# A change to a kernel

A Trainium2 kernel in raw Bass. Each change is traced through the code before it is run; then its result is given, and at the end why.

## The inputs

From the reference program:

~~~python
D_MODEL = 2048
BATCH = 1
SEQ = 256
DEPTH = 1
DEC_BATCH = 1
DEC_SEQ = 32
PAST_LEN = 256
CHUNK = 64
Q_BLOCK = 128
ROPE_THETA = 500000.0
EPS = 1e-6
A_HEADS = 8
A_KV_HEADS = 2
A_HEAD_DIM = 128
A_ROT = A_HEAD_DIM // 4
A_WIDTH = A_HEADS * A_HEAD_DIM
IDX_HEADS = 16
IDX_DIM = 64
IDX_ROT = IDX_DIM // 4
TOPK_MAX = 256
B_HEADS = 8
Q_LORA = 512
KV_LORA = 512
NOPE_DIM = 128
ROPE_DIM = 64
V_DIM = 128
B_WIDTH = B_HEADS * V_DIM
SPLIT_SIZES = (A_WIDTH, A_KV_HEADS * A_HEAD_DIM, A_KV_HEADS * A_HEAD_DIM, A_WIDTH,
               IDX_HEADS * IDX_DIM, IDX_DIM, IDX_HEADS,
               Q_LORA, KV_LORA, ROPE_DIM, B_WIDTH, 2 * D_MODEL)
PROJ_WIDTH = sum(SPLIT_SIZES)
kernel_name = 'dsa_mla_gated_hybrid_stream_step'
_drawn_inputs = setup_inputs
def setup_inputs(seed: int = 0) -> dict:
    key = jax.random.key(seed)
    ks = jax.random.split(key, 20)
    f32 = jnp.float32
    nrm = lambda k, shape, s: jax.random.normal(k, shape, f32) * s
    return {
        'x_prompt': nrm(ks[0], (BATCH, SEQ, D_MODEL), 1.0),
        'x_sample': nrm(ks[1], (DEC_BATCH, DEC_SEQ, D_MODEL), 1.0),
        'cache_a_k': nrm(ks[2], (DEPTH, DEC_BATCH, PAST_LEN, A_KV_HEADS, A_HEAD_DIM), 1.0),
        'cache_a_v': nrm(ks[3], (DEPTH, DEC_BATCH, PAST_LEN, A_KV_HEADS, A_HEAD_DIM), 1.0),
        'cache_idx_k': nrm(ks[4], (DEPTH, DEC_BATCH, PAST_LEN, IDX_DIM), 1.0),
        'cache_mla_ckv': nrm(ks[5], (DEPTH, DEC_BATCH, PAST_LEN, KV_LORA), 1.0),
        'cache_mla_krope': nrm(ks[6], (DEPTH, DEC_BATCH, PAST_LEN, ROPE_DIM), 1.0),
        'norm_g': 1.0 + nrm(ks[7], (DEPTH, D_MODEL), 0.01),
        'w_in': nrm(ks[8], (DEPTH, D_MODEL, PROJ_WIDTH), D_MODEL ** -0.5),
        'w_uq': nrm(ks[9], (DEPTH, Q_LORA, B_HEADS, NOPE_DIM + ROPE_DIM), Q_LORA ** -0.5),
        'q_norm_g': 1.0 + nrm(ks[10], (DEPTH, Q_LORA), 0.01),
        'kv_norm_g': 1.0 + nrm(ks[11], (DEPTH, KV_LORA), 0.01),
        'w_uk': nrm(ks[12], (DEPTH, KV_LORA, B_HEADS, NOPE_DIM), KV_LORA ** -0.5),
        'w_uv': nrm(ks[13], (DEPTH, KV_LORA, B_HEADS, V_DIM), KV_LORA ** -0.5),
        'w_o_a': nrm(ks[14], (DEPTH, A_WIDTH, D_MODEL), A_WIDTH ** -0.5),
        'w_o_b': nrm(ks[15], (DEPTH, B_WIDTH, D_MODEL), B_WIDTH ** -0.5),
        'w_out': nrm(ks[16], (DEPTH, D_MODEL, D_MODEL), D_MODEL ** -0.5),
        'final_g': 1.0 + nrm(ks[17], (D_MODEL,), 0.01),
    }
def setup_inputs(seed=0):
    import zlib
    import numpy as np
    out = dict(_drawn_inputs(seed))
    spreads = {}
    factors = {'cache_mla_krope': 3.687,
     'norm_g': 5.558,
     'q_norm_g': 8.0,
     'kv_norm_g': 5.511,
     'final_g': 5.651}
    for name, (base, spread) in spreads.items():
        noise = np.random.default_rng([zlib.crc32(name.encode()), seed]).standard_normal(out[name].shape)
        drawn = base * np.exp(spread * noise) if base else spread * noise
        out[name] = __import__('jax').numpy.asarray(drawn.astype(out[name].dtype))
    for name, factor in factors.items():
        out[name] = (out[name] * factor).astype(out[name].dtype)
    return out
~~~

## The kernel

This version passes the check below. Parts that the changes do not touch are left out, as marked.

~~~python
from contextlib import ExitStack
import numpy as np
import concourse.bass as bass
from concourse import mybir
F32 = mybir.dt.float32
F32R = mybir.dt.float32r
ALU = mybir.AluOpType
ACT = mybir.ActivationFunctionType
AX_X = mybir.AxisListType.X
P = 128
D_MODEL = 2048
SEQ, DEC, PAST = 256, 32, 256
NTOK = DEC + SEQ
NKEY = PAST + NTOK
CHUNK = 64
EPS = 1e-6
ROPE_THETA = 500000.0
A_HEADS, A_KV, A_DIM = 8, 2, 128
GRP = A_HEADS // A_KV
IDX_HEADS, IDX_DIM = 16, 64
B_HEADS, NOPE, ROPE = 8, 128, 64
LORA = 512
KD = D_MODEL // P
KL = LORA // P
KH = KD // 2
TOPK_PROMPT = SEQ // 4
TOPK_SAMPLE = (PAST + DEC) // 4
NEG = -1e30
TAKEN = -3e38
A_SCALE = A_DIM ** -0.5
B_SCALE = (NOPE + ROPE) ** -0.5
COL_AQ, COL_AK, COL_AV, COL_AGATE, COL_IQ, COL_IK, COL_IW, COL_CQ, COL_CKV, COL_KR, COL_BGATE, COL_MG, PROJ = (
    0, 1024, 1280, 1536, 2560, 3584, 3648, 3664, 4176, 4688, 4752, 5776, 9872)
TOK = [(0, DEC), (DEC, P), (DEC + P, P)]
NEW = PAST
PROMPT = PAST + DEC
LAG = 4
SPLIT_AT = {3: 1, KD // 2 + LAG: 2}
DVE_LAST, ACT_LAST = (1, 0), 2
RAW = 4
G_SMALL, G_IQ, G_AK, G_AV, G_CQ, G_AQ, G_FILL_A, G_FILL_B, G_MG, G_GATE, G_END = 0, 1, 5, 6, 7, 11, 15, 19, 23, 31, 39
STEP_AK = 2 * G_AK
STEP_CQ = 2 * G_CQ
STEP_FILL_A = 2 * G_FILL_A
STEP_UQ = 2 * G_FILL_B
STEP_UK = STEP_UQ + 4
STEP_UV = STEP_UK + 2
STEP_FILL_B = STEP_UV + 2
LATE = STEP_FILL_B - STEP_UQ
STEP_MG = STEP_FILL_B + 8
STEP_GATE = STEP_MG + 16
STEP_Y = STEP_GATE + 16
STEP_OUT = STEP_Y + 16
def steps_of(group):
    return 2 * group + (LATE if group >= G_FILL_B else 0)
def merge_tile(group):
    return {G_FILL_A: 8, G_FILL_B: 0, G_MG: 16}[max(g for g in (G_FILL_A, G_FILL_B, G_MG) if g <= group)] \
        + 2 * (group - max(g for g in (G_FILL_A, G_FILL_B, G_MG) if g <= group))
class Tally:
    def __init__(self, sem):
        self.sem, self.n, self.it, self.per = sem, 0, None, 0
    def add(self, ins):
        ins.then_inc(self.sem, 1)
        self.n += 1
        return self.now()
    def now(self):
        return self.n if self.it is None else self.it * self.per + self.n
    def enter(self, it, per):
        self.it, self.per, self.start = it, per, self.n
    def leave(self, turns):
        assert self.n - self.start == self.per, (self.n - self.start, self.per)
        self.n, self.it = self.start + self.per * turns, None
def attention_units():
    units = []
    for g in range(A_KV):
        units.append(("A", 0, g))
        units += [("A", kind, h) for h in range(GRP * g, GRP * g + GRP) for kind in (1, 2)]
    for g in range(2):
        units.append(("B", 0, g))
        units += [("B", kind, h) for h in range(4 * g, 4 * g + 4) for kind in (1, 2)]
    return units
HALF_TILE = KH
FILLING = 4 * 4 * HALF_TILE
def filling(turn, units, filled):
    left = FILLING - filled
    return range(filled + turn * left // (units + 1), filled + (turn + 1) * left // (units + 1)) if turn >= 0 else ()
UNITS = attention_units()
N_A = sum(u[0] == "A" for u in UNITS)
KEYS = [(0, PAST + DEC), (PROMPT, P), (PROMPT, 2 * P)]
KEY_TILES = [[(0, P, 0), (P, P, 1), (2 * P, DEC, 2)], [(0, P, 3)], [(0, P, 3), (P, P, 4)]]
V_TILES = [0, P, NEW, PROMPT, PROMPT + P]
def indexer_units():
    return [(tt, tuple(range(h, h + n))) for tt, n in ((1, 4), (2, 2), (0, 1)) for h in range(0, IDX_HEADS, n)]
IDX_UNITS = indexer_units()
IDX_PIECES = 8
FILLED_A = 14
def units_after(piece):
    turns = IDX_PIECES - 1
    return range((piece - 1) * len(IDX_UNITS) // turns, piece * len(IDX_UNITS) // turns) if piece else ()
def rotated_before(group):
    return group - (G_AQ - G_AV if group >= G_AQ else 0)
def roped_by(group):
    return rotated_before(group) + 2
SWAP_16 = [(i + 16) % 32 for i in range(32)]
SWAP_8 = [(i + 8) % 16 if i < 16 else i for i in range(32)]
def hybrid_layer(nc, d):
    def rows(ap, k):
        return ap.rearrange("(k p) n -> p k n", p=P)
# ... lines 109 to 116 left out
    with ctx:
        def sem(name):
            return ctx.enter_context(nc.semaphore(name))
        def at(name, shape, offset, dtype=F32):
            t = nc.alloc_sbuf_tensor_at(name, shape, dtype, offset=offset)
            end = offset + 4 * int(np.prod(shape[1:]))
            assert end <= nc.sbuf_usable_end, (name, end)
            return t, end
        def row(start, *parts):
            made = []
            for name, shape, *dtype in parts:
                t, start = at(name, shape, start, *dtype)
                start = -(-start // 32) * 32
                made.append(t)
            return (*made, start)
# ... lines 132 to 144 left out
        at_f = at_x + 18432
        at_y = at_f + 32 * NTOK
        at_v = at_y + 32 * NTOK + 32 * NKEY + 16 * NTOK
        kr_t, _ = at("kr_t", [P, 2, NKEY], arena)
        x_tok, _ = at("x_tok", [P, 3, D_MODEL], at_y)
        x_sq, dve_sq, diag, d_end = row(at_x, ("x_sq", [P, 2, D_MODEL]), ("dve_sq", [P, D_MODEL]), ("diag", [P, 3, P]))
        assert d_end <= at_y
        probs_a, masked, probs_ta, aq_t, ka_t, va_past, kv_tok, work, at_l = row(
            at_y, ("probs_a", [P, 2, PAST + DEC]), ("masked", [P, 2, PAST + DEC]), ("probs_ta", [P, 2, 3, P]),
            ("aq_t", [P, 8, NTOK]), ("ka_t", [P, A_KV, NKEY]), ("va_past", [P, 2, 256]), ("kv_tok", [P, 3, 512]),
            ("work", [P, 3, PAST + DEC]))
        cq_hi, cq_lo, ckv_tok, iw_tok, top8, ik_tok, kr_tok, _ = row(
            at_l, ("cq_hi", [P, KL, NTOK], F32R), ("cq_lo", [P, KL, NTOK], F32R), ("ckv_tok", [P, 3, LORA]),
            ("iw_tok", [P, 3, IDX_HEADS]), ("top8", [P, 2, 8]), ("ik_tok", [P, 3, P]), ("kr_tok", [P, 3, ROPE]))
        ckv_past, score, s_end = row(at_y, ("ckv_past", [P, 2, LORA]), ("score", [P, 3, PAST + DEC]))
        relu_ring, _ = at("relu_ring", [P, 4, 512], at_l)
        k_past, idx_past, kr_past, _ = row(
            at_l + 32 * NTOK, ("k_past", [P, 2, 256]), ("idx_past", [P, 2, 2 * IDX_DIM]), ("kr_past", [P, 2, 2 * ROPE]))
        iq_t, _ = at("iq_t", [P, 8, NTOK], at_f)
        lora_z, _ = at("lora_z", [P, 2, KL, NTOK], at_f)
        ik_t, ik_z, kr_swap, _ = row(at_x, ("ik_t", [P, 2, NKEY]), ("ik_z", [P, NTOK]), ("kr_swap", [P, NTOK]))
        ckv_hi, ckv_lo, _ = row(at_x, ("ckv_hi", [P, KL, NKEY], F32R), ("ckv_lo", [P, KL, NKEY], F32R))
        probs_b, probs_tb, p_end = row(at_x, ("probs_b", [P, 2, PAST + DEC]), ("probs_tb", [P, 2, 3, P]))
        assert p_end <= at_f - 32 * NTOK
        qn_t, kb_t, qr_z, v_start = row(
            at_y, ("qn_t", [P, 8, NTOK]), ("kb_t", [P, B_HEADS, NKEY]), ("qr_z", [P, 4, NTOK]))
        assert v_start == at_v
        qr_t = qr_z
        vb, _ = at("vb", [P, 5, 1024], at_v)
        qr_swap, _ = at("qr_swap", [P, 4, NTOK], at_l + 32 * NTOK)
        merge_g, _ = at("merge_g", [P, 32, NTOK], at_f - 32 * NTOK)
        og_hi, gate_t, gate_x, y_a, y_b, _ = row(
            at_y + 64 * NTOK, ("og_hi", [P, 16, NTOK], F32R), ("gate_t", [P, 2, 2, NTOK]),
            ("gate_x", [P, 2, 2, NTOK]), ("y_a", [P, 2, NTOK]), ("y_b", [P, 2, NTOK]))
        m_hi, m_lo = x_hi, x_lo
        h_tok, _ = at("h_tok", [P, 3, D_MODEL], at_f - 32 * NTOK)
        final_g, h_stage, h_sum, h_sq, h_ss, _ = row(
            at_y + 64 * NTOK, ("final_g_sb", [P, D_MODEL]), ("h_stage", [P, 2, 2, NTOK]),
            ("h_sum", [P, 2, 3, 256]), ("h_sq", [P, 256]), ("h_ss", [P, 3, 8]))
        ps = ctx.enter_context(nc.psum_tensor("ps", [P, 8, 512], F32))
        def pair(n):
            return ps[:, 2 * (n % 2):2 * (n % 2) + 2, 0:NTOK]
        raw_landed = [sem(f"raw_landed{i}") for i in range(RAW)]
        hi_done, lo_done, step_done = sem("hi_done"), sem("lo_done"), sem("step_done")
        pair_read, stage_used = sem("pair_read"), sem("stage_used")
        x_landed = [sem(f"x_landed{i}") for i in range(3)]
        halves_cleared = sem("halves_cleared")
        rope_landed, lora_g_landed = sem("rope_landed"), sem("lora_g_landed")
        consts_landed, past_landed, va_landed = sem("consts_landed"), sem("past_landed"), sem("va_landed")
        ckv_past_landed, res_landed, fg_landed = sem("ckv_past_landed"), sem("res_landed"), sem("fg_landed")
        ss_done, var_done, root_done, diag_done = (sem(n) for n in ("ss_done", "var_done", "root_done", "diag_done"))
        xt_ready, xhi_done, xlo_done = sem("xt_ready"), sem("xhi_done"), sem("xlo_done")
        small_copied, roped, tr_ready, tr_copied = (sem(n) for n in ("small_copied", "roped", "tr_ready", "tr_copied"))
        iw_scaled = sem("iw_scaled")
        idx_ready, relu_done, idx_added = sem("idx_ready"), sem("relu_done"), sem("idx_added")
        lora_copied, sq_done, sumsq_ready, lat_var_done, lat_root_done, lat_normed = (
            sem(n) for n in ("lora_copied", "sq_done", "sumsq_ready", "lat_var_done", "lat_root_done", "lat_normed"))
        lat_hi, lat_lo, past_lat_ready, past_lat_hi, past_lat_lo, tok_ready, tok_copied = (
            sem(n) for n in ("lat_hi", "lat_lo", "past_lat_ready", "past_lat_hi", "past_lat_lo", "tok_ready",
                             "tok_copied"))
        h_weighted, h_rstd, h_ready_act = sem("h_weighted"), sem("h_rstd"), sem("h_ready_act")
        ones_set, ss_cleared, h_cleared = sem("ones_set"), sem("ss_cleared"), sem("h_cleared")
        scores_ready, scores_read, neg_ready, p_ready, pn_ready = (
            sem(n) for n in ("scores_ready", "scores_read", "neg_ready", "p_ready", "pn_ready"))
        pt_ready, pt_copied, o_ready, o_copied = (sem(n) for n in ("pt_ready", "pt_copied", "o_ready", "o_copied"))
        bias_done = sem("bias_done")
        uq_ready, uq_copied, q_roped = sem("uq_ready"), sem("uq_copied"), sem("q_roped")
        uk_ready, uk_copied, uv_ready, uv_copied = (sem(n) for n in ("uk_ready", "uk_copied", "uv_ready", "uv_copied"))
        gate_ready, gate_used, gated_hi_done, gated_lo_done = (
            sem(n) for n in ("gate_ready", "gate_used", "gated_hi_done", "gated_lo_done"))
        y_ready, y_read, m_done = sem("y_ready"), sem("y_read"), sem("m_done")
        hT_copied, ht_ready, h_added, h_squared, h_ready = (
            sem(n) for n in ("hT_copied", "ht_ready", "h_added", "h_squared", "h_ready"))
        h_var_done, h_root_done = sem("h_var_done"), sem("h_root_done")
        dve_self, act_self = sem("dve_self"), sem("act_self")
        kv_out, ckv_out, y_out = sem("kv_out"), sem("ckv_out"), sem("y_out")
        block = ctx.enter_context(nc.Block())
        def landed(step, it=0):
            return 16 * (step // RAW + 1) + (16 if step % RAW < 2 else 0) + 16 * it
        @block.sync
        def _(sp):
            for tt, (t0, n) in enumerate(TOK):
                src = d["x_sample"] if tt == 0 else d["x_prompt"][t0 - DEC:t0 - DEC + n, :]
                sp.dma_start(x_tok[0:n, tt, :], src).then_inc(x_landed[tt], 16)
            def load(step, src, it=0, part=slice(0, 2048)):
                if step >= RAW:
                    sp.wait_ge(lo_done, step - RAW + 1 + RAW * it)
                dst = raw[:, step % RAW, part].rearrange("p (k n) -> p k n", k=src.shape[1])
                sp.dma_start(dst, src).then_inc(raw_landed[step % RAW], 16)
            def load_w_in(group, turns, col):
                with sp.Fori(0, turns) as it:
                    for j in range(4):
                        load(steps_of(group) + j, w_in[:, KH * (j % 2):KH * (j % 2) + KH,
                                                       bass.ds(it * 512 + (col + 256 * (j // 2)), 256)], it)
            for half in range(2):
                dst = raw[:, half, :].rearrange("p (k n) -> p k n", k=KH)
                for m, col in enumerate((COL_IK, COL_KR)):
                    sp.dma_start(dst[:, :, m * P:(m + 1) * P],
                                 w_in[:, KH * half:KH * half + KH, col:col + P]).then_inc(raw_landed[half], 16)
            for j in range(8):
                col = COL_IQ + 256 * (j // 2)
                load(steps_of(G_IQ) + j, w_in[:, KH * (j % 2):KH * (j % 2) + KH, col:col + 256])
            for j in range(4):
                col = COL_AK + 256 * (j // 2)
                load(STEP_AK + j, w_in[:, KH * (j % 2):KH * (j % 2) + KH, col:col + 256])
            load_w_in(G_CQ, 2, COL_CQ)
            load_w_in(G_AQ, 2, COL_AQ)
            load_w_in(G_FILL_A, 2, COL_MG + P * merge_tile(G_FILL_A))
            for j in range(4):
                load(STEP_UQ + j, w_uq[:, :, 384 * j:384 * j + 384], part=slice(0, 4 * 384))
            for j in range(2):
                load(STEP_UK + j, w_uk[:, :, 512 * j:512 * j + 512])
            for j in range(2):
                load(STEP_UV + j, w_uv[:, :, 512 * j:512 * j + 512])
            load_w_in(G_FILL_B, 2, COL_MG + P * merge_tile(G_FILL_B))
            load_w_in(G_MG, 4, COL_MG + P * merge_tile(G_MG))
            load_w_in(G_GATE, 2, COL_AGATE)
            load_w_in(G_GATE + 4, 2, COL_BGATE)
            with sp.Fori(0, 4) as it:
                for j in range(4):
                    w = (w_oa, w_ob)[j % 2]
                    load(STEP_Y + j, w[:, :, bass.ds(it * 512 + 256 * (j // 2), 256)], it)
            with sp.Fori(0, 4) as it:
                for j in range(4):
                    load(STEP_OUT + j, w_out[:, KH * (j % 2):KH * (j % 2) + KH,
                                             bass.ds(it * 512 + 256 * (j // 2), 256)], it)
            for tt, half, by_act, count in ((1, 0, False, 1), (2, 0, True, 1), (1, 1, False, 2), (2, 1, True, 2),
                                            (0, 0, False, 3), (0, 1, False, 4)):
# ... lines 273 to 282 left out
        def _(pool):
# ... lines 284 to 288 left out
            for b, name in enumerate(("q_norm_g", "kv_norm_g")):
                pool.dma_start(lora_g[:, b, :], d[name]).then_inc(lora_g_landed, 16)
            pool.dma_start(k_past[:], rows(d["cache_a_k"], 2)).then_inc(past_landed, 16)
            for dup in range(2):
# ... lines 293 to 304 left out
                def out(name):
                    return d[name + "_sample"] if tt == 0 else d[name + "_prompt"][t0 - DEC:t0 - DEC + n, :]
# ... lines 307 to 311 left out
            for tt, (t0, n) in enumerate(TOK):
                dst = d["new_ckv_sample"] if tt == 0 else d["new_ckv_prompt"][t0 - DEC:t0 - DEC + n, :]
                pool.dma_start(dst, ckv_tok[0:n, tt, :]).then_inc(ckv_out, 16)
            pool.wait_ge(m_done, 8)
            for tt, (t0, n) in enumerate(TOK):
                src = d["x_sample"] if tt == 0 else d["x_prompt"][t0 - DEC:t0 - DEC + n, :]
# ... lines 318 to 323 left out
        def _(pe):
            def three(out, hi, lo, x_h, x_l, first, last):
                nc.tensor.matmul(out, hi, x_h, start=first, stop=False)
                nc.tensor.matmul(out, hi, x_l, start=False, stop=False)
                return nc.tensor.matmul(out, lo, x_h, start=False, stop=last)
            def weights(step, k):
                cols = 1536 if STEP_UQ <= step < STEP_UK else 2048
                return [w[:, step % 2, 0:cols].rearrange("p (k n) -> p k n", k=k) for w in (w_hi, w_lo)]
            def tile_part(step, group, half, m, ks, x_h, x_l):
                hi, lo = weights(step, KH)
                cols = slice(m * P, (m + 1) * P)
                for k in ks:
                    last = three(pair(group)[:, m, :], hi[:, k, cols], lo[:, k, cols], x_h[:, KH * half + k, :],
                                 x_l[:, KH * half + k, :], half == 0 and k == 0, half == 1 and k == KH - 1)
                return last
            def half_group(step, group, half, x_h, x_l, it=0):
                pe.wait_ge(lo_done, step + 1 + RAW * it)
                tile_part(step, group, half, 0, range(KH), x_h, x_l)
                tile_part(step, group, half, 1, range(KH), x_h, x_l).then_inc(step_done, 1)
# ... lines 343 to 355 left out
            def w_in_group(group, it=0):
                if group >= 2:
                    pe.wait_ge(pair_read, group - 1 + 2 * it)
                for half in range(2):
                    half_group(steps_of(group) + half, group, half, x_hi, x_lo, it)
            def w_in_groups(group, turns):
                with pe.Fori(0, turns) as it:
                    for j in range(2):
                        w_in_group(group + j, it)
# ... lines 365 to 430 left out
            def sums_of_squares(b):
                pe.wait_ge(sq_done, b + 1)
                for k in range(KL):
                    last = nc.tensor.matmul(ps[:, 4 + b, 0:NTOK], ones[:], sq_z[:, k, :], start=k == 0, stop=k == KL - 1)
                last.then_inc(sumsq_ready, 1)
            w_in_group(G_CQ + 1)
            w_in_group(G_CQ + 2)
# ... lines 438 to 450 left out
            for g in range(1, 4):
                w_in_group(G_AQ + g)
            pe.wait_ge(lat_normed, 2 * KL)
            pe.wait_ge(past_lat_lo, 2)
            for tt, (t0, n) in enumerate(TOK):
# ... lines 456 to 473 left out
            def turn_probs(u):
                pe.wait_ge(pn_ready, u + 1)
                if u >= 1:
                    pe.wait_ge(pt_copied, u)
                probs = (probs_a, probs_b)[u >= N_A]
                for j, (off, nk, _) in enumerate(KEY_TILES[UNITS[u][1]]):
                    last = nc.tensor.transpose(ps[0:nk, 6, j * P:(j + 1) * P], probs[:, u % 2, off:off + nk], ident[:])
                last.then_inc(pt_ready, 1)
            def values(u):
# ... lines 483 to 488 left out
                width = P // len(heads)
                probs_t = (probs_ta, probs_tb)[u >= N_A]
                for i, hh in enumerate(heads):
                    for j, (_, nk, t) in enumerate(tiles):
# ... lines 493 to 501 left out
                last.then_inc(o_ready, 1)
            def attention(first, end, group, filled):
                scores(first)
                for u in range(first, end):
                    fill(group, filling(u - first, end - first, filled))
                    if u + 1 < end:
                        scores(u + 1)
                    turn_probs(u)
                    if u > first:
                        values(u - 1)
                fill(group, filling(end - first, end - first, filled))
                values(end - 1)
            fill(G_FILL_A, range(FILLED_A))
            pe.wait_ge(tok_copied, 3)
            pe.wait_ge(roped, roped_by(G_AQ + 3))
            pe.wait_ge(va_landed, 16)
            attention(0, N_A, G_FILL_A, FILLED_A)
            pe.wait_ge(lat_lo, 2)
            pe.wait_ge(pair_read, G_FILL_B - 1)
# ... lines 521 to 575 left out
            pe.wait_ge(uk_copied, B_HEADS)
            attention(N_A, len(UNITS), G_FILL_B, 0)
            w_in_groups(G_MG, 4)
            w_in_groups(G_GATE, 4)
            def branch_out(step, group, b, it=0):
# ... lines 581 to 583 left out
                else:
                    pe.wait_ge(y_read, 2 * group + b - 1 + 4 * it)
                hi, lo = weights(step, KH)
                for m in range(2):
# ... lines 588 to 599 left out
            def out_half(j, half, it=0):
                if isinstance(it, int) and j < 2:
                    if j == 0:
                        pe.wait_ge(m_done, 4 + 4 * half)
                    if half == 0:
                        pe.wait_ge(y_read, 15 + j)
                elif half == 0:
                    pe.wait_ge(hT_copied, j - 1 + 2 * it)
                half_group(STEP_OUT + 2 * j + half, j + 1, half, m_hi, m_lo, it)
            def turn_out(j, it=0):
                pe.wait_ge(hT_copied, j + 1 + 2 * it)
                if not (isinstance(it, int) and j == 0):
                    pe.wait_ge(h_added, 3 * j + 6 * it)
                for tt, (t0, n) in enumerate(TOK):
                    for m in range(2):
                        last = nc.tensor.transpose(ps[0:n, 4 + tt, m * P:(m + 1) * P], h_stage[:, j % 2, m, t0:t0 + n],
                                                   ident[:])
                last.then_inc(ht_ready, 1)
# ... lines 618 to 629 left out
        def _(act):
            def split_hi(step, it=0):
                act.wait_ge(raw_landed[step % RAW], landed(step, it))
                if step >= 2:
                    act.wait_ge(step_done, step - 1 + RAW * it)
                n = 1536 if STEP_UQ <= step < STEP_UK else 2048
                nc.scalar.copy(w_hi[:, step % 2, 0:n], raw[:, step % RAW, 0:n]).then_inc(hi_done, 1)
            def group_ready(group, it=0):
                act.wait_ge(step_done, steps_of(group) + 2 + RAW * it)
# ... lines 639 to 657 left out
            def to_stage(group):
                group_ready(group)
                if group >= G_AQ:
                    act.wait_ge(stage_used, max(rotated_before(group) - 1, G_AK + 1))
                elif group >= 2:
                    act.wait_ge(stage_used, group - 1)
                nc.scalar.copy(z_stage[:, group % 2, :, :], pair(group)).then_inc(pair_read, 1)
# ... lines 665 to 701 left out
            for g in range(G_CQ, G_AQ):
# ... lines 703 to 717 left out
                if g in (G_CQ + 1, G_CQ + 3):
                    act.wait_ge(pair_read, g + 1)
                    if b == 1:
                        act.wait_ge(sumsq_ready, 1)
                    nc.scalar.activation(sq_z[:], lora_z[:, b, :, :], ACT.Square).then_inc(sq_done, 1)
            for g in range(G_AQ, G_FILL_A):
                split_hi(2 * g + 2)
                if g == G_FILL_A - 1:
                    act.wait_ge(lat_normed, 2 * KL)
                    nc.scalar.copy(cq_hi[:], lora_z[:, 0, :, :]).then_inc(lat_hi, 1)
                    nc.scalar.copy(ckv_hi[:, :, NEW:NKEY], lora_z[:, 1, :, :]).then_inc(lat_hi, 1)
                    to_stage(g)
                split_hi(2 * g + 3)
                if g < G_FILL_A - 1:
                    to_stage(g)
                if g == G_AQ:
                    act.wait_ge(lat_var_done, 1)
                    nc.scalar.activation(lat_r[:], lat_var[:], ACT.Sqrt).then_inc(lat_root_done, 1)
                    nc.scalar.activation(root[:, 3:4], ones[:, 0:1], ACT.Exp)
            for tt, (_, n) in enumerate(TOK):
                act.wait_ge(tok_ready, tt + 1)
                nc.scalar.copy(ckv_tok[0:n, tt, :], ps[0:n, 4 + tt, :]).then_inc(tok_copied, 1)
            def exponentials(u):
                branch, kind, _ = UNITS[u]
                nk = KEYS[kind][1]
                act.wait_ge(neg_ready, u + 1)
                if u >= 2:
                    act.wait_ge(pt_ready, u - 1)
                probs = (probs_a, probs_b)[u >= N_A]
                src = masked[:, u % 2, 0:nk] if branch == "A" else ps[:, 4 + u % 2, 0:nk]
                nc.scalar.activation(probs[:, u % 2, 0:nk], src, ACT.Exp, bias=neg_mx[:, u % 2:u % 2 + 1],
                                     scale=A_SCALE if branch == "A" else B_SCALE,
                                     accum_out=sum_p[:, u % 2:u % 2 + 1]).then_inc(p_ready, 1)
            def copy_turned(u):
# ... lines 752 to 754 left out
                tiles = KEY_TILES[UNITS[u][1]]
                probs_t = (probs_ta, probs_tb)[u >= N_A]
                full = sum(nk == P for _, nk, _ in tiles)
                last = nc.scalar.copy(probs_t[:, u % 2, 0:full, :],
# ... lines 759 to 763 left out
            def merge_tanh(group, it=0):
                group_ready(group, it)
                nc.scalar.activation(merge_g[:, bass.ds(it * 4 + merge_tile(group), 2), :], pair(group), ACT.Tanh,
                                     scale=0.5).then_inc(pair_read, 1)
            def after(group, part):
                for i in part:
                    if i % (2 * HALF_TILE) == 2 * HALF_TILE - 1:
                        split_hi(steps_of(group) + i // (2 * HALF_TILE) + 2)
                    if i % (4 * HALF_TILE) == 4 * HALF_TILE - 1:
                        if group == G_FILL_A:
                            act.wait_ge(lat_lo, 2)
                        merge_tanh(group + i // (4 * HALF_TILE))
            def attention(first, end, group, filled):
                exponentials(first)
                for u in range(first, end):
                    after(group, filling(u - first - 1, end - first, filled))
                    copy_turned(u)
                    if u + 1 < end:
                        exponentials(u + 1)
                for turn in range(end - first - 1, end - first + 1):
                    after(group, filling(turn, end - first, filled))
            after(G_FILL_A, range(FILLED_A))
            attention(0, N_A, G_FILL_A, FILLED_A)
            act.wait_ge(kv_out, 12 * 16)
            act.wait_ge(ckv_out, 48)
            act.wait_ge(o_ready, N_A)
            for j in range(4):
                for i in range(3):
# ... lines 792 to 805 left out
                               ps[:, 2 - 2 * (h % 2):4 - 2 * (h % 2), 0:NKEY // 2]).then_inc(uk_copied, 1)
                if h % 4 == 3:
                    split_hi(STEP_UV + h // 4)
            for half in range(2):
                split_hi(STEP_FILL_B + half)
            act.wait_ge(uv_ready, 10)
            attention(N_A, len(UNITS), G_FILL_B, 0)
            for half in range(2):
                split_hi(STEP_MG + 2 + half)
            act.wait_ge(o_copied, len(UNITS))
            merge_tanh(G_MG)
            with act.Fori(0, 3) as it:
                for j in range(2, 4):
                    for half in range(2):
                        split_hi(STEP_MG + 2 * j + half, it)
                    merge_tanh(G_MG + j - 1, it)
            for half in range(2):
                split_hi(STEP_GATE + half)
            merge_tanh(G_GATE - 1)
            def gate_tanh(group, it=0):
                group_ready(group, it)
                if not (isinstance(it, int) and group < G_GATE + 2):
                    act.wait_ge(gate_used, group - G_GATE - 1 + 2 * it)
                nc.scalar.activation(gate_t[:, group % 2, :, :], pair(group), ACT.Tanh, scale=0.5).then_inc(gate_ready, 1)
            def gated_hi(group, it=0):
                act.wait_ge(gate_used, group - G_GATE + 1 + 2 * it)
                nc.scalar.copy(og_hi[:, bass.ds(it * 4 + 2 * (group - G_GATE), 2), :], gate_x[:, group % 2, :, :])\
                    .then_inc(gated_hi_done, 1)
            for half in range(2):
                split_hi(STEP_GATE + 2 + half)
            gate_tanh(G_GATE)
            with act.Fori(0, 3) as it:
                for j in range(2, 4):
                    split_hi(STEP_GATE + 2 * j, it)
                    gated_hi(G_GATE + j - 2, it)
                    split_hi(STEP_GATE + 2 * j + 1, it)
                    gate_tanh(G_GATE + j - 1, it)
            split_hi(STEP_Y)
            gated_hi(G_END - 2)
            gate_tanh(G_END - 1)
            split_hi(STEP_Y + 1)
            gated_hi(G_END - 1)
            for half in range(2):
                split_hi(STEP_Y + 2 + half)
            with act.Fori(0, 3) as it:
                for j in range(4):
                    split_hi(STEP_Y + 4 + j, it)
            def to_h_stage(j):
                act.wait_ge(step_done, STEP_OUT + 2 * j + 2)
                if j >= 2:
                    act.wait_ge(ht_ready, j - 1)
                nc.scalar.activation(h_stage[:, j % 2, :, :], pair(j + 1), ACT.Copy, scale=0.25).then_inc(hT_copied, 1)
            def squares(j):
                for tt, (_, n) in enumerate(TOK):
                    act.wait_ge(h_added, 3 * j + tt + 1)
                    if j + tt:
                        act.wait_ge(h_squared, 3 * j + tt)
                    nc.scalar.activation(h_sq[0:n, :], h_sum[0:n, j % 2, tt, :], ACT.Square,
                                         accum_out=h_ss[0:n, tt, j:j + 1]).then_inc(h_squared, 1)
            for half in range(2):
                split_hi(STEP_OUT + half)
            nc.scalar.activation(root[:, 3:4], ones[:, 0:1], ACT.Sqrt)
            act.wait_ge(m_done, 8)
            for j in range(1, 8):
                for half in range(2):
                    split_hi(STEP_OUT + 2 * j + half)
                to_h_stage(j - 1)
                if j >= 2:
                    squares(j - 2)
            squares(6)
            to_h_stage(7)
            squares(7)
            act.wait_ge(h_var_done, 1)
            nc.scalar.activation(root[:, 0:3], var[:, 0:3], ACT.Sqrt).then_inc(h_root_done, 1)
            act.wait_ge(h_rstd, 1)
            act.wait_ge(h_weighted, 1)
            n = TOK[ACT_LAST][1]
            for half in range(2):
                cols = slice(half * D_MODEL // 2, (half + 1) * D_MODEL // 2)
                nc.scalar.activation(h_tok[0:n, ACT_LAST, cols], h_tok[0:n, ACT_LAST, cols], ACT.Copy,
                                     scale=rstd[0:n, ACT_LAST:ACT_LAST + 1]).then_inc(h_ready_act, 1)
        @block.vector
        def _(dve):
            own = Tally(dve_self)
            def settled(ins):
                dve.wait_ge(dve_self, own.add(ins))
            def split_lo(step, it=0):
                dve.wait_ge(hi_done, step + 1 + RAW * it)
                n = 1536 if STEP_UQ <= step < STEP_UK else 2048
                nc.vector.tensor_tensor(w_lo[:, step % 2, 0:n], raw[:, step % RAW, 0:n],
                                        w_hi[:, step % 2, 0:n].bitcast(F32), ALU.subtract).then_inc(lo_done, 1)
            def refine(r, v, t):
                settled(nc.vector.tensor_tensor(t, r, r, ALU.mult))
                settled(nc.vector.tensor_tensor(t, t, v, ALU.mult))
                settled(nc.vector.tensor_scalar(t, t, -0.5, 1.5, ALU.mult, ALU.add))
                settled(nc.vector.tensor_tensor(r, r, t, ALU.mult))
            nc.vector.memset(ss[:], 1.0).then_inc(ss_cleared, 1)
            dve.wait_ge(ss_cleared, 1)
            for i, (tt, part) in enumerate(((0, slice(0, D_MODEL)), (2, slice(D_MODEL // 2, D_MODEL)))):
                n = TOK[tt][1]
                dve.wait_ge(x_landed[tt], 16)
                col = (0, 3)[i]
                settled(nc.vector.tensor_tensor_reduce(
                    out=dve_sq[0:n, part], in0=x_tok[0:n, tt, part], in1=x_tok[0:n, tt, part], scale=1.0, scalar=0.0,
                    op0=ALU.mult, op1=ALU.add, accum_out=ss[0:n, col:col + 1]))
            dve.wait_ge(ss_done, 1)
            settled(nc.vector.tensor_tensor(ss[:, 2:3], ss[:, 2:3], ss[:, 3:4], ALU.add))
# ... lines 913 to 929 left out
            def table(i, like):
                return rope_tab[:, i:i + 1, :].broadcast_to(like)
            def rotate(group, dst, kind, mask):
                shape = [P, 2, NTOK]
                dve.wait_ge(pair_read, group + 1)
                z = z_stage[:, group % 2, :, :]
                settled(nc.vector.stream_shuffle(z_shuf[:], z, mask))
                nc.vector.tensor_tensor(z_cos[:], z, table(2 * kind, shape), ALU.mult).then_inc(stage_used, 1)
                settled(nc.vector.tensor_tensor(z_shuf[:], z_shuf[:], table(2 * kind + 1, shape), ALU.mult))
                dve.wait_ge(stage_used, rotated_before(group) + 1)
                nc.vector.tensor_tensor(dst, z_cos[:], z_shuf[:], ALU.add).then_inc(roped, 1)
                dve.wait_ge(roped, roped_by(group))
# ... lines 942 to 987 left out
                            ins = nc.vector.scalar_tensor_tensor(out=s, in0=r, scalar=w, in1=s, op0=ALU.mult,
                                                                 op1=ALU.add)
                        if j < len(heads) - 1:
                            settled(ins)
                    ins.then_inc(idx_added, 1)
                    dve.wait_ge(idx_added, u + 1)
            for tt in (1, 2):
                settled(nc.vector.memset(score[0:CHUNK, tt, KEYS[tt][1] - CHUNK:KEYS[tt][1]], TAKEN))
            def take_eight(tt, r):
                n, nk = TOK[tt][1], KEYS[tt][1]
                src = score if r == 0 else work
                settled(nc.vector.max(top8[0:n, 0, :], src[0:n, tt, 0:nk]))
                settled(nc.vector.match_replace(work[0:n, tt, 0:nk], top8[0:n, 0, :], src[0:n, tt, 0:nk], TAKEN))
            def selection(tt):
                n, nk = TOK[tt][1], KEYS[tt][1]
                w = work[0:n, tt, 0:nk]
                settled(nc.vector.tensor_tensor(w, w, score[0:n, tt, 0:nk], ALU.not_equal))
                settled(nc.vector.tensor_scalar(w, w, -1.0, -NEG, ALU.add, ALU.mult))
            rounds = [(1, r) for r in range(TOPK_PROMPT // 8)] + [(2, r) for r in range(TOPK_PROMPT // 8)] \
                + [(0, r) for r in range(TOPK_SAMPLE // 8)]
            def take_rounds(i):
                n_steps = 9
                for tt, r in rounds[i * len(rounds) // n_steps:(i + 1) * len(rounds) // n_steps]:
                    take_eight(tt, r)
                if i in (11, 14):
                    selection(i // 14)
                if i == 14:
                    selection(2)
            for i in range(STEP_FILL_A - STEP_CQ):
                g, half = G_CQ + i // 2, i % 2
                if g < G_FILL_A - 1 or half == 0:
                    split_lo(STEP_CQ + 2 + i)
                take_rounds(i)
                if g >= G_AQ and half == 1:
                    rotate(g, aq_t[:, 2 * (g - G_AQ):2 * (g - G_AQ) + 2, :], 0, SWAP_16)
                if g == G_CQ + 3 and half == 0:
                    for b in range(2):
                        dve.wait_ge(past_lat_hi, b + 1)
                        cols = slice(2 * b, 2 * b + 2)
                        nc.vector.tensor_tensor(ckv_lo[:, cols, 0:PAST], ps[:, 6 + b, :].rearrange("p (k t) -> p k t", k=2),
                                                ckv_hi[:, cols, 0:PAST].bitcast(F32), ALU.subtract).then_inc(past_lat_lo, 1)
                if g == G_AQ and half == 1:
                    for b in range(2):
                        dve.wait_ge(sumsq_ready, b + 1)
                        last = nc.vector.tensor_scalar(lat_var[:, b, :], ps[:, 4 + b, 0:NTOK], 1.0 / LORA, EPS, ALU.mult,
                                                       ALU.add)
                    last.then_inc(lat_var_done, 1)
                if g == G_AQ + 1 and half == 0:
                    dve.wait_ge(lat_root_done, 1)
                    settled(nc.vector.reciprocal(lat_r[:], lat_r[:]))
                if g == G_AQ + 2 and half == 0:
                    refine(lat_r[:], lat_var[:], z_cos[:])
                if g == G_AQ + 2:
                    b = half
                    for k in range(KL):
                        nc.vector.scalar_tensor_tensor(
                            out=lora_z[:, b, k, :], in0=lora_z[:, b, k, :], scalar=lora_g[:, b, k:k + 1],
                            in1=lat_r[:, b, :], op0=ALU.mult, op1=ALU.mult).then_inc(lat_normed, 1)
            dve.wait_ge(lat_normed, 2 * KL)
            split_lo(STEP_FILL_A + 1)
            for q in range(1, 4):
                settled(nc.vector.tensor_copy(work[DEC * q:DEC * q + DEC, 0, :], work[0:DEC, 0, :]))
            def cq_low():
                dve.wait_ge(lat_hi, 1)
                nc.vector.tensor_tensor(cq_lo[:], lora_z[:, 0, :, :], cq_hi[:].bitcast(F32), ALU.subtract)\
                    .then_inc(lat_lo, 1)
            def ckv_low():
                dve.wait_ge(lat_hi, 2)
                nc.vector.tensor_tensor(ckv_lo[:, :, NEW:NKEY], lora_z[:, 1, :, :], ckv_hi[:, :, NEW:NKEY].bitcast(F32),
                                        ALU.subtract).then_inc(lat_lo, 1)
            def row_max(u):
                branch, kind, _ = UNITS[u]
                nk, bank, i = KEYS[kind][1], 4 + u % 2, u % 2
                dve.wait_ge(scores_ready, u + 1)
                if branch == "A":
                    nc.vector.tensor_tensor_reduce(out=masked[:, i, 0:nk], in0=ps[:, bank, 0:nk], in1=work[:, kind, 0:nk],
                                                   scale=1.0, scalar=TAKEN, op0=ALU.add, op1=ALU.max,
                                                   accum_out=mx[:, i:i + 1]).then_inc(scores_read, 1)
                    dve.wait_ge(scores_read, u + 1)
                else:
                    if kind:
                        settled(nc.vector.memset(ps[0:CHUNK, bank, nk - CHUNK:nk], NEG))
                    settled(nc.vector.tensor_reduce(mx[:, i:i + 1], ps[:, bank, 0:nk], AX_X, ALU.max))
                nc.vector.tensor_scalar(neg_mx[:, i:i + 1], mx[:, i:i + 1], -(A_SCALE if branch == "A" else B_SCALE),
                                        None, ALU.mult).then_inc(neg_ready, 1)
            def normalise(u):
                nk, i = KEYS[UNITS[u][1]][1], u % 2
                probs = (probs_a, probs_b)[u >= N_A]
                dve.wait_ge(p_ready, u + 1)
                settled(nc.vector.reciprocal(inv_p[:, i:i + 1], sum_p[:, i:i + 1]))
                nc.vector.tensor_scalar(probs[:, i, 0:nk], probs[:, i, 0:nk], inv_p[:, i:i + 1], None,
                                        ALU.mult).then_inc(pn_ready, 1)
            def copy_out(u):
                branch, kind, h = UNITS[u]
                t0, n = TOK[kind]
                base = 0 if branch == "A" else 8
                dve.wait_ge(o_ready, u + 1)
                if kind == 0:
                    ins = nc.vector.tensor_copy(o_t[:, base + 4 * h:base + 4 * h + 4, 0:DEC],
                                                ps[:, 7, 0:P].rearrange("p (h t) -> p h t", h=4))
                else:
                    ins = nc.vector.tensor_copy(o_t[:, base + h, t0:t0 + n], ps[:, 7, 0:P])
                ins.then_inc(o_copied, 1)
            def after(group, part, first=True, last=True):
                for i in part:
                    if i % (2 * HALF_TILE) == 2 * HALF_TILE - 1:
                        step = steps_of(group) + i // (2 * HALF_TILE) + 2
                        dve.wait_ge(hi_done, step + 1)
                        for cols, wanted in ((slice(0, 1024), first), (slice(1024, 2048), last)):
                            if wanted:
                                ins = nc.vector.tensor_tensor(w_lo[:, step % 2, cols], raw[:, step % RAW, cols],
                                                              w_hi[:, step % 2, cols].bitcast(F32), ALU.subtract)
                        if last:
                            ins.then_inc(lo_done, 1)
            def attention(first, end, group, filled, late):
                row_max(first)
                for u in range(first, end):
                    normalise(u)
                    done = filling(u - first - 1, end - first, filled)
                    after(group, done, last=False)
                    if u + 1 < end:
                        row_max(u + 1)
                    after(group, done, first=False)
                    if u - first in late:
                        late[u - first]()
                    if u > first:
                        copy_out(u - 1)
                after(group, filling(end - first - 1, end - first, filled))
                copy_out(end - 1)
                after(group, filling(end - first, end - first, filled))
            attention(0, N_A, G_FILL_A, FILLED_A, late={0: cq_low, 2: ckv_low})
            for j in range(2, 6):
                split_lo(STEP_UQ + j)
            dve.wait_ge(uq_copied, 12)
            shape = [P, 4, NTOK]
            settled(nc.vector.tensor_tensor(qr_z[:], qr_z[:], table(4, shape), ALU.mult))
            settled(nc.vector.tensor_tensor(qr_swap[:], qr_swap[:], table(5, shape), ALU.mult))
            nc.vector.tensor_tensor(qr_t[:], qr_z[:], qr_swap[:], ALU.add).then_inc(q_roped, 1)
            for half in range(2):
                split_lo(STEP_UV + half)
            dve.wait_ge(q_roped, 1)
            dve.wait_ge(ckv_out, 48)
            for n in range(10):
                dve.wait_ge(uv_ready, n + 1)
                nc.vector.tensor_copy(vb[:, n % 5, 512 * (n // 5):512 * (n // 5) + 512], ps[:, (n + 2) % 4, :])\
                    .then_inc(uv_copied, 1)
                if n == 7:
                    split_lo(STEP_FILL_B)
            attention(N_A, len(UNITS), G_FILL_B, 0, late={0: lambda: split_lo(STEP_FILL_B + 1)})
            for half in range(2):
                split_lo(STEP_MG + 2 + half)
            with dve.Fori(0, 3) as it:
                for j in range(4):
                    split_lo(STEP_MG + 4 + j, it)
            for half in range(2):
                split_lo(STEP_GATE + half)
            def gated(group, it=0):
                dve.wait_ge(gate_ready, group - G_GATE + 1 + 2 * it)
                t, x = gate_t[:, group % 2, :, :], gate_x[:, group % 2, :, :]
                nc.vector.scalar_tensor_tensor(out=t, in0=t, scalar=1.0, in1=pair(group), op0=ALU.add, op1=ALU.mult)\
                    .then_inc(pair_read, 1)
                dve.wait_ge(pair_read, group + 1 + 2 * it)
                nc.vector.tensor_tensor(x, t, o_t[:, bass.ds(it * 4 + 2 * (group - G_GATE), 2), :], ALU.mult)\
                    .then_inc(gate_used, 1)
            def gated_lo(group, it=0):
                dve.wait_ge(gated_hi_done, group - G_GATE + 1 + 2 * it)
                tiles = bass.ds(it * 4 + 2 * (group - G_GATE), 2)
                nc.vector.tensor_tensor(og_lo[:, tiles, :], gate_x[:, group % 2, :, :], og_hi[:, tiles, :].bitcast(F32),
                                        ALU.subtract).then_inc(gated_lo_done, 1)
            for half in range(2):
                split_lo(STEP_GATE + 2 + half)
            gated(G_GATE)
            with dve.Fori(0, 3) as it:
                for j in range(2, 4):
                    split_lo(STEP_GATE + 2 * j, it)
                    gated_lo(G_GATE + j - 2, it)
                    split_lo(STEP_GATE + 2 * j + 1, it)
                    gated(G_GATE + j - 1, it)
            split_lo(STEP_Y)
            gated_lo(G_END - 2)
            gated(G_END - 1)
            split_lo(STEP_Y + 1)
            gated_lo(G_END - 1)
            def merge_a(j, it=0):
                dve.wait_ge(step_done, STEP_Y + 2 * j + 1 + RAW * it)
                settled(nc.vector.scalar_tensor_tensor(out=y_a[:], in0=merge_g[:, bass.ds(it * 4 + 2 * j, 2), :],
                                                       scalar=1.0, in1=ps[:, 2:4, 0:NTOK], op0=ALU.add, op1=ALU.mult))
                nc.vector.sem_inc(y_read, 1)
            def merge_b(j, it=0):
                dve.wait_ge(step_done, STEP_Y + 2 * j + 2 + RAW * it)
                tiles = bass.ds(it * 4 + 2 * j, 2)
                nc.vector.scalar_tensor_tensor(out=y_b[:], in0=merge_g[:, bass.ds(it * 4 + 16 + 2 * j, 2), :],
                                               scalar=1.0, in1=ps[:, 0:2, 0:NTOK], op0=ALU.add, op1=ALU.mult)\
                    .then_inc(y_read, 1)
                dve.wait_ge(y_read, 2 * j + 2 + 4 * it)
                settled(nc.vector.tensor_tensor(y_a[:], y_a[:], y_b[:], ALU.add))
                settled(nc.vector.tensor_copy(m_hi[:, tiles, :], y_a[:]))
                nc.vector.tensor_tensor(m_lo[:, tiles, :], y_a[:], m_hi[:, tiles, :].bitcast(F32),
                                        ALU.subtract).then_inc(m_done, 1)
                dve.wait_ge(m_done, j + 1 + 2 * it)
            merge_a(0)
            split_lo(STEP_Y + 2)
# ... lines 1190 to 1216 left out
            for half in range(2):
                split_lo(STEP_OUT + 2 + half)
            nc.vector.memset(h_ss[:], 1.0).then_inc(h_cleared, 1)
            dve.wait_ge(res_landed, 48)
            dve.wait_ge(fg_landed, 16)
# ... lines 1222 to 1246 left out
        half = rot // 2
# ... lines 1248 to 1256 left out
OUTPUTS = [("y_prompt", (SEQ, D_MODEL)), ("y_sample", (DEC, D_MODEL))] + [
# ... lines 1258 to 1260 left out
SHAPES = [(1, SEQ, D_MODEL), (1, DEC, D_MODEL)] + [
    (1, 1, n, *width) for n in (SEQ, DEC)
    for width in ((A_KV, A_DIM), (A_KV, A_DIM), (IDX_DIM,), (LORA,), (ROPE,))]
def kernel(**inputs):
# ... lines 1265 to 1281 left out
    d = {k[3:]: nc.dram_tensor(k, a.shape, F32, kind="ExternalInput").ap() for k, a in arrays.items()}
    for name, shape in OUTPUTS:
        d[name] = nc.dram_tensor(f"out_{name}", shape, F32, kind="ExternalOutput").ap()
# ... lines 1285 to 1288 left out
~~~

## The check

Each version is built for the chip and then run in the instruction-level simulator with its race detector on. The run must end, and the outputs must be finite and agree with the reference within bounds. A version can fail by a data race, a semaphore race, a deadlock, NaN or inf, wrong values, a read of memory that it has not written, or a refusal by the build. The simulator fills memory that was never written with NaN and refuses most reads of bytes that still belong to an earlier tile.

## Change 1, to the kernel above

~~~diff
--- before.py
+++ after.py
@@ -1115,7 +1115,7 @@
                 after(group, filling(end - first - 1, end - first, filled))
                 copy_out(end - 1)
                 after(group, filling(end - first, end - first, filled))
-            attention(0, N_A, G_FILL_A, FILLED_A, late={0: cq_low, 2: ckv_low})
+            attention(0, N_A, G_FILL_A, FILLED_A, late={2: cq_low, 4: ckv_low})
             for j in range(2, 6):
                 split_lo(STEP_UQ + j)
             dve.wait_ge(uq_copied, 12)
~~~

### Trace

1. The diff has one hunk, on the vector engine's first `attention` call. `cq_low` moves from turn 0 to turn 2 and `ckv_low` from turn 2 to turn 4. It touches `cq_lo`, `cq_hi`, `ckv_lo[:, :, NEW:NKEY]`, `ckv_hi`, `lora_z`, and the semaphores `lat_hi` (waited) and `lat_lo` (incremented). No shape, bank or instruction count changes.

2. Both keys are still reached. N_A = 2 × (1 + 8) = 18, so `u - first` runs 0..17. `cq_low` gives `lat_lo` = 1 and `ckv_low` gives 2, in the same order as before. The `lat_hi` waits are met by ACT's copies before its attention, so they hold sooner relative to the later calls.

3. The printed waiters on `lat_lo` are PE's `pe.wait_ge(lat_lo, 2)` after all of attention A, and ACT's `act.wait_ge(lat_lo, 2)` in `after`, for `i % 32 == 31` with `group == G_FILL_A`. Question: can ACT block there on a DVE turn that itself needs ACT?

4. Filling ranges: HALF_TILE = 8, FILLING = 128, left = 128 − 14 = 114, units + 1 = 19, so 6 per turn. Turn t covers 14 + 6t to 19 + 6t. Turn 0 is 14..19, turn 1 is 20..25, turn 2 is 26..31, turn 17 is 116..121, turn 18 is 122..127. Index 31 falls in turn 2. The opening `after(G_FILL_A, range(14))` holds neither 15 nor 31.

5. ACT's order: `exponentials(0)`, then per u: `after(filling(u-1))`, `copy_turned(u)`, `exponentials(u+1)`.
 - u=0: nothing filled, `copy_turned(0)`, `exponentials(1)`, so `p_ready` reaches 2.
 - u=1: turn 0, i=15 gives `split_hi(30+0+2 = 32)`, then `exponentials(2)`, so `p_ready` reaches 3.
 - u=2: turn 1 has no event, then `exponentials(3)`, so `p_ready` reaches 4.
 - u=3: turn 2, i=31 gives `split_hi(33)`, then `act.wait_ge(lat_lo, 2)`, then `merge_tanh(15)`.
 ACT stands at that wait before `copy_turned(3)` and `exponentials(4)`, with `p_ready` at most 4.

6. DVE's order per u: `normalise(u)`, `after`, `row_max(u+1)`, `after`, `late[u]`, `copy_out(u-1)`. `normalise(u)` begins with `dve.wait_ge(p_ready, u + 1)`.
 - Passing version: `ckv_low` is at u=2, behind `normalise(2)`, which needs `p_ready` ≥ 3. ACT gives that in its u=1, so `lat_lo` = 2 arrives without ACT going past its u=3 wait.
 - Changed version, u=2: `cq_low` runs and `lat_lo` = 1.
 - u=3: `normalise(3)` needs 4, which is available. `after` at i=31 waits for `hi_done` ≥ 34, given by `split_hi(33)` ahead of ACT's wait. `row_max(4)` and `copy_out(2)` follow if PE supplies them.
 - u=4: `normalise(4)` waits for `p_ready` ≥ 5, and `ckv_low` stands after it in the stream.

7. Is there another source for either count? `p_ready` is incremented in the printed code only in `exponentials`, and the fifth increment is `exponentials(4)`, behind ACT's `lat_lo` wait. `lat_lo` is incremented in the printed code only by `cq_low` and `ckv_low`, and a total of 2 matches both waiters. So ACT waits for `lat_lo` ≥ 2, which needs `ckv_low`, which is behind `p_ready` ≥ 5, which needs ACT past its wait. The Trainium skill, page "PSUM — Partial Sum Buffer", states that the ScalarE and VectorE queues are strict FIFO, so neither engine passes its blocked wait. The cycle is closed on every schedule. PE then stops too, at the latest at `pe.wait_ge(pn_ready, 5)` in `turn_probs(4)`.

8. Could a race come before the hang? Offsets relative to at_f:
 - `lora_z` spans 0..9216 bytes. `merge_g` starts at −9216 with 1152 bytes per tile, and `merge_tile(15)` = 8 puts tiles 8..9 at 0..2304, over `lora_z[:, 0]`. That write is behind the `lat_lo` wait and never issues.
 - `cq_lo` lies in the `at_l` row, 4608 bytes after `cq_hi`. It is apart from `probs_a`, `masked`, `probs_ta` and `work`, which end at `at_l`, so the later write at turn 2 meets none of those attention buffers.
 - The read of `cq_hi` follows `dve.wait_ge(lat_hi, 1)`, and the read of `lora_z` follows `dve.wait_ge(lat_normed, 2 * KL)`.
 - PE's printed guard `pe.wait_ge(lat_lo, 2)` precedes the uq steps.
 The bodies of `fill`, `scores`, `values` and `copy_turned` are partly left out, and the cycle in step 7 does not depend on them.

9. Weighing: the build sees the same instructions and operands, and no unordered access was found up to turn 3. The ACT–DVE cycle through `lat_lo` and `p_ready` is certain, and it should be met at ACT's u=3 and DVE's u=4 of attention A. The run is expected to deadlock there.

Verdict before the run: it deadlocks (chance of passing: 2 in 100).

### Result

The version deadlocked.

~~~text
DeadlockException: Deadlock detected!
simulate(): machine quiescent with 17 timeline(s) still parked — deadlock:
  core 0 I-2308: parked on SemWait { wait: SyncWait { sync_type: semaphore, id: 159, ant_name: Some("pn_ready"), wait_mode: sem_ge_imm, wait_value: Some(5), wait_reg: None }, receive_overhead_ns: 12 }
  core 0 I-287: parked on SemWait { wait: SyncWait { sync_type: semaphore, id: 105, ant_name: Some("lo_done"), wait_mode: sem_ge_imm, wait_value: Some(35), wait_reg: None }, receive_overhead_ns: 0 }
  core 0 I-5478: parked on SemWait { wait: SyncWait { sync_type: semaphore, id: 143, ant_name: Some("lat_lo"), wait_mode: sem_ge_imm, wait_value: Some(2), wait_reg: None }, receive_overhead_ns: 4 }
  core 0 I-600: parked on SemWait { wait: SyncWait { sync_type: semaphore, id: 178, ant_name: Some("m_done"), wait_mode: sem_ge_imm, wait_value: Some(8), wait_reg: None }, receive_overhead_ns: 8 }
  core 0 I-6735: parked on SemWait { wait: SyncWait { sync_type: semaphore, id: 158, ant_name: Some("p_ready"), wait_mode: sem_ge_imm, wait_value: Some(5), wait_reg: None }, receive_overhead_ns: 7 }
[cut]
~~~

## Trying a fix

Step 7 found this cycle: ACT is parked on `lat_lo` ≥ 2, DVE on `p_ready` ≥ 5 in `normalise(4)`, PE on `pn_ready` ≥ 5. The fault is key 4. `ckv_low` must precede `normalise(4)`; turn 3 is the latest such place. The printed list is cut.

~~~diff
--- before.py
+++ after.py
@@ -1116,5 +1116,5 @@
                 copy_out(end - 1)
                 after(group, filling(end - first, end - first, filled))
-            attention(0, N_A, G_FILL_A, FILLED_A, late={2: cq_low, 4: ckv_low})
+            attention(0, N_A, G_FILL_A, FILLED_A, late={2: cq_low, 3: ckv_low})
             for j in range(2, 6):
                 split_lo(STEP_UQ + j)
~~~

The failed run took DVE through turn 3 and PE to `turn_probs(4)` while ACT was parked, so `ckv_low` at turn 3 is reached and `lat_lo` becomes 2. Both calls remain later than originally, in the same order, and `merge_tanh` still waits before it overwrites `lora_z`. The remaining risk is a left-out access to `cq_lo` or `ckv_lo` ordered only by the earlier turns, which is unlikely because the printed PE guard follows attention A. Chance of passing: 96 in 100.

The patched version passed the check.

The run confirms that `ckv_low` at turn 3 lets ACT pass its wait, and it found no race from the left-out accesses; it was not run on a chip. The patch cures the fault and adds no wait. It gives up one of the two turns by which the change deferred `ckv_low`; `cq_low` stays at turn 2. Moving ACT's `merge_tanh(15)` with its wait behind `exponentials(4)` is another place, untested.

## Why change 1 failed

A wait can be met only if its increment stands ahead of everything that needs the waiter's own later work; this follows from the printed order of the two engines. Before the change, `ckv_low` at turn 2 stood behind `normalise(2)`, which needs `p_ready` 3, and ACT gives that at u = 1. With `cq_low` at turn 2, a wait such as the one on `lat_lo` is needed at ACT's `merge_tanh(15)`, since `merge_g` tiles 8..9 overlie `lora_z[:, 0]`, which `cq_low` reads. Tiles from 12..13 on overlie `lora_z[:, 1]`, read by `ckv_low`; the code asks for 2 at every merge of this group range.

A chip would hang too (not run): the Trainium skill, page "Debugging Trainium Hangs", names unsatisfiable semaphore waits as a cause of hangs.

The trace in hindsight. The forecast of a deadlock was right. Step 7 decided it, on the counts of steps 4 to 6, and these hold.

Step 6 left `row_max(4)` and `copy_out(2)` open with "if PE supplies them", since `scores` and `values` are partly left out. DVE's place in the failing run shows that both were passed. In the patched version `ckv_low` at turn 3 stands behind `row_max(4)` and ahead of `copy_out(2)`, so it relies only on the first. Step 7's claims on the sources of `lat_lo` and `p_ready` covered printed lines only; the parked waits show that no unseen increment met them. The patched version's pass shows no second fault.

To carry over. When an increment moves to a later turn of a loop, find the turn at which each waiter on that semaphore blocks, and count what the waiter has signalled by then. Check that every wait ahead of the moved increment that needs the waiter's signals, directly or through another engine, is met by those counts.
